# A change to a kernel

A Trainium2 kernel in Tile. Each change is traced through the code before it is run; then its result is given, and at the end why.

## The inputs

From the reference program:

~~~python
D_MODEL = 1024
BATCH = 1
SEQ = 2048
DEPTH = 1
DN_HEADS = 4
DN_HEAD_DIM = 128
DN_WIDTH = DN_HEADS * DN_HEAD_DIM
DN_QKV_WIDTH = 3 * DN_WIDTH
DN_CONV = 4
DN_CHUNK = 64
SWA_HEADS = 8
SWA_KV_HEADS = 2
SWA_HEAD_DIM = 64
SWA_GROUP = SWA_HEADS // SWA_KV_HEADS
SWA_WIDTH = SWA_HEADS * SWA_HEAD_DIM
SWA_KV_WIDTH = SWA_KV_HEADS * SWA_HEAD_DIM
WINDOW = 128
SWA_BLOCK = 128
REL_BUCKETS = 32
REL_MAX_DIST = 128
N_BRANCHES = 2
D_FF = ((8 * D_MODEL // 3 + 255) // 256) * 256
D_IN = DN_QKV_WIDTH + DN_WIDTH + 2 * DN_HEADS + SWA_WIDTH + 2 * SWA_KV_WIDTH + N_BRANCHES * D_MODEL
EPS = 1e-6
kernel_name = "hybrid_gdn_swa_gated_merge"
_drawn_inputs = setup_inputs
def setup_inputs(seed: int = 0) -> dict:
    key = jax.random.key(seed)
    ks = jax.random.split(key, 20)
    f32 = jnp.float32
    L = DEPTH
    def nrm(k, shape, scale):
        return jax.random.normal(k, shape, f32) * scale
    dt = jnp.exp(jax.random.uniform(ks[5], (L, DN_HEADS), f32, math.log(1e-3), math.log(1e-1)))
    return {
        "x": nrm(ks[0], (BATCH, SEQ, D_MODEL), 1.0),
        "attn_norm": 1.0 + nrm(ks[1], (L, D_MODEL), 0.02),
        "w_in": nrm(ks[2], (L, D_MODEL, D_IN), D_MODEL ** -0.5),
        "dn_conv": nrm(ks[3], (L, DN_CONV, DN_QKV_WIDTH), DN_CONV ** -0.5),
        "dn_a_log": jnp.log(jax.random.uniform(ks[4], (L, DN_HEADS), f32, 1.0, 16.0)),
        "dn_dt_bias": dt + jnp.log(-jnp.expm1(-dt)),
        "dn_out_norm": 1.0 + nrm(ks[6], (L, DN_HEAD_DIM), 0.02),
        "swa_q_norm": 1.0 + nrm(ks[7], (L, SWA_HEAD_DIM), 0.02),
        "swa_k_norm": 1.0 + nrm(ks[8], (L, SWA_HEAD_DIM), 0.02),
        "swa_sinks": nrm(ks[9], (L, SWA_HEADS), 0.5),
        "rel_bias": nrm(ks[10], (REL_BUCKETS, SWA_HEADS), 0.1),
        "w_branch_dn": nrm(ks[11], (L, DN_WIDTH, D_MODEL), DN_WIDTH ** -0.5),
        "w_branch_swa": nrm(ks[12], (L, SWA_WIDTH, D_MODEL), SWA_WIDTH ** -0.5),
        "w_out": nrm(ks[13], (L, D_MODEL, D_MODEL), D_MODEL ** -0.5),
        "ffn_norm": 1.0 + nrm(ks[14], (L, D_MODEL), 0.02),
        "w_gate": nrm(ks[15], (L, D_MODEL, D_FF), D_MODEL ** -0.5),
        "w_up": nrm(ks[16], (L, D_MODEL, D_FF), D_MODEL ** -0.5),
        "w_down": nrm(ks[17], (L, D_FF, D_MODEL), D_FF ** -0.5),
    }
def setup_inputs(seed=0):
    import zlib
    import numpy as np
    out = dict(_drawn_inputs(seed))
    spreads = {}
    factors = {'attn_norm': 4.384,
     'dn_out_norm': 8.0,
     'swa_q_norm': 8.0,
     'swa_k_norm': 8.0,
     'swa_sinks': 200.0,
     'rel_bias': 24.277,
     'ffn_norm': 13.859}
    for name, (base, spread) in spreads.items():
        noise = np.random.default_rng([zlib.crc32(name.encode()), seed]).standard_normal(out[name].shape)
        drawn = base * np.exp(spread * noise) if base else spread * noise
        out[name] = __import__('jax').numpy.asarray(drawn.astype(out[name].dtype))
    for name, factor in factors.items():
        out[name] = (out[name] * factor).astype(out[name].dtype)
    return out
~~~

## The kernel

This version passes the check below.

~~~python
from contextlib import ExitStack
import numpy as np
import concourse.bass as bass
import concourse.tile as tile
from concourse import mybir
from concourse._compat import with_exitstack
F32 = mybir.dt.float32
F32R = mybir.dt.float32r
I32 = mybir.dt.int32
AF = mybir.ActivationFunctionType
ALU = mybir.AluOpType
AX = mybir.AxisListType
P = 128
S = 2048
D = 1024
KT = D // P
TB = 512
NT = TB // P
NB = S // TB
NH = 4
NQ = 8
DH = 64
DFF = 2816
NF = DFF // P
FSPLIT = (4, 4, 4, 4, 4, 2)
NU = 73
EPS = 1e-6
NEG = -1e30
C_ID, C_SL, C_U, C_BS, C_M16, C_M32, C_M64 = range(7)
C_BLK = 7
C_I16 = 8 * P
NCST = 8 * P + 16
KEYS = (
    [("dn", h, ty) for h in range(NH) for ty in range(4)] + [("sq", u) for u in range(4)]
    + [("g", m, a) for m in range(KT) for a in range(2)] + [("br", a, j) for a in range(2) for j in range(KT // 2)]
    + [("wo", hf, u) for hf in range(2) for u in range(4)]
    + [("up", f, a) for f in range(NF) for a in range(2)]
    + [("down", part, hf, u) for part in range(len(FSPLIT)) for hf in range(2) for u in range(FSPLIT[part] // 2)])
UNITS = {k: i for i, k in enumerate(KEYS)}
class Emitter:
    def __init__(self, ctx, tc, ins, out, nblocks):
        self.tc, self.nc, self.out = tc, tc.nc, out
        self.__dict__.update(ins)
        self.nblocks = nblocks
        pool = lambda name, bufs, **kw: ctx.enter_context(tc.tile_pool(name=name, bufs=bufs, **kw))
        self.cp = pool("const", 1)
        self.tp = pool("tiny", 2)
        self.wp = pool("w", 3)
        self.up = pool("u", NU)
        self.pacc = pool("acc", 4, space=bass.MemoryType.PSUM)
        self.paux = pool("aux", 4, space=bass.MemoryType.PSUM)
        self.nsub = 0
        self.pool_subs = 0
    def u(self, shape, dt=F32, name="u"):
        return self.up.tile([P] + list(shape), dt, name=name, tag="u")
    def pair(self, name):
        return [self.u([TB], F32R, name=name) for _ in range(2)]
    def tiny(self, shape, name, bufs=2):
        return self.tp.tile([P] + list(shape), F32, name=name, tag=name, bufs=bufs)
    def acc(self):
        return self.pacc.tile([P, TB], F32, name="acc", tag="acc")
    def aux(self):
        return self.paux.tile([P, TB], F32, name="aux", tag="aux")
    def weights(self, key, a):
        nc = self.nc
        n = a * 264 if key[0] == "skv" else 1024
        src = self.w_skv[key[1]] if key[0] == "skv" else self.w_all[UNITS[key]]
        raw = self.wp.tile([P, 1056], F32, name="wraw", tag="wraw")
        nc.sync.dma_start(out=raw[:, :n], in_=src)
        hl = []
        for j in range(2):
            hi = self.wp.tile([P, 528], F32R, name="whi", tag="whi", bufs=5)
            lo = self.wp.tile([P, 528], F32R, name="wlo", tag="wlo", bufs=5)
            r = raw[:, j * n // 2:(j + 1) * n // 2]
            nc.scalar.activation(hi[:, :n // 2], r, AF.Copy)
            self.nsub += 1
            eng = nc.gpsimd if self.pool_subs and self.nsub % self.pool_subs == 0 else nc.vector
            eng.tensor_tensor(out=lo[:, :n // 2], in0=r, in1=hi[:, :n // 2], op=ALU.subtract)
            hl.append([t[:, :n // 2].rearrange("p (a m) -> p a m", a=a // 2) for t in (hi, lo)])
        h = a // 2
        return lambda k: (hl[k // h][0][:, k % h], hl[k // h][1][:, k % h])
    def mm3(self, ps, lh, ll, rh, rl, first, last):
        mm = self.nc.tensor.matmul
        mm(ps, lh, rh, start=first, stop=False)
        mm(ps, lh, rl, start=False, stop=False)
        mm(ps, ll, rh, start=False, stop=last)
    def chan_gemm(self, ps, w, acts, k0=0):
        n = len(acts)
        for k, a in enumerate(acts):
            self.mm3(ps, *w(k0 + k), a[0], a[1], k == 0, k == n - 1)
            if k % 2 == 1:
                yield
    def tok_mm(self, ps, a, ts, wk, first, last):
        mm = self.nc.tensor.matmul
        mm(ps, a[0][:, ts], wk[0], start=first, stop=False)
        mm(ps, a[1][:, ts], wk[0], start=False, stop=False)
        mm(ps, a[0][:, ts], wk[1], start=False, stop=last)
    def rsqrt(self, y, x, t):
        v = self.nc.vector
        yi, xi = y.bitcast(I32), x.bitcast(I32)
        v.tensor_scalar(out=yi, in0=xi, scalar1=1, scalar2=None, op0=ALU.logical_shift_right)
        v.tensor_scalar(out=yi, in0=yi, scalar1=-1.0, scalar2=float(0x5F3759DF), op0=ALU.mult, op1=ALU.add)
        for _ in range(3):
            v.tensor_tensor(out=t, in0=y, in1=y, op=ALU.mult)
            v.scalar_tensor_tensor(out=t, in0=t, scalar=-0.5, in1=x, op0=ALU.mult, op1=ALU.mult)
            v.scalar_tensor_tensor(out=y, in0=t, scalar=1.5, in1=y, op0=ALU.add, op1=ALU.mult)
    def setup(self):
        nc, cp = self.nc, self.cp
        self.c = cp.tile([P, NCST], F32, name="cst_sb")
        nc.scalar.dma_start(out=self.c, in_=self.cst)
        cm = lambda i: self.c[:, i * P:(i + 1) * P]
        self.ident = cm(C_ID)
        self.sl, self.um, self.bs = cm(C_SL), cm(C_U), cm(C_BS)
        self.mlev = [cm(C_M16), cm(C_M32), cm(C_M64)]
        self.i16 = self.c[:, C_I16:C_I16 + 16]
        self.blk = cp.tile([P, P], F32R, name="blk")
        nc.scalar.activation(self.blk, cm(C_BLK), AF.Copy)
        self.g1 = cp.tile([P, KT], F32, name="g1")
        self.g2 = cp.tile([P, KT], F32, name="g2")
        self.cw = cp.tile([P, 12, 4], F32, name="cw")
        self.og = cp.tile([P, 1], F32, name="og")
        self.qkg = cp.tile([P, 2], F32, name="qkg")
        self.hp = cp.tile([P, 2, NH], F32, name="hp")
        self.snk = cp.tile([P, NQ], F32, name="snk")
        nc.scalar.dma_start(out=self.g1, in_=self.attn_norm)
        nc.scalar.dma_start(out=self.g2, in_=self.ffn_norm)
        nc.scalar.dma_start(out=self.cw, in_=self.conv)
        nc.scalar.dma_start(out=self.og, in_=self.out_gain)
        nc.scalar.dma_start(out=self.qkg, in_=self.qk_gain)
        nc.scalar.dma_start(out=self.hp, in_=self.head_par.partition_broadcast(P))
        nc.scalar.dma_start(out=self.snk, in_=self.sinks.partition_broadcast(P))
        nc.vector.tensor_scalar(out=self.og, in0=self.og, scalar1=0.5, scalar2=None, op0=ALU.mult)
        self.qg = cp.tile([P, 1], F32, name="qg")
        nc.vector.scalar_tensor_tensor(out=self.qg, in0=self.qkg[:, 0:1], scalar=DH ** -0.5,
                                       in1=self.qkg[:, 1:2], op0=ALU.mult, op1=ALU.mult)
        self.nea = cp.tile([P, NH], F32, name="nea")
        nc.scalar.activation(self.nea, self.hp[:, 0], AF.Exp)
        nc.vector.tensor_scalar(out=self.nea, in0=self.nea, scalar1=-1.0, scalar2=None, op0=ALU.mult)
        self.ccar = cp.tile([P, 12, 3], F32, name="ccar")
        nc.vector.memset(self.ccar, 0.0)
        self.state = cp.tile([P, NH, P], F32, name="state")
        nc.vector.memset(self.state, 0.0)
        self.kcar = cp.tile([P, 2, 2, P], F32R, name="kcar")
        self.vcar = cp.tile([P, P], F32, name="vcar")
        rb = self.u([8], name="rb")
        nc.scalar.dma_start(out=rb[0:33, :], in_=self.rel_bias)
        oh = self.u([384], name="oh")
        nc.scalar.dma_start(out=oh[0:33, :], in_=self.onehot)
        ps = self.aux()
        nc.tensor.matmul(ps[0:8, 0:384], rb[0:33, :], oh[0:33, :], start=True, stop=True)
        tab = self.u([384], name="tab")
        nc.vector.tensor_copy(out=tab[0:8, :], in_=ps[0:8, 0:384])
        anti = self.u([P], name="anti")
        nc.scalar.dma_start(out=anti, in_=self.flip)
        self.bias = cp.tile([P, NQ, 2 * P], F32, name="bias")
        bt = [self.u([2, 2 * P], name="bt") for _ in range(4)]
        for h in range(NQ):
            row = tab[h:h + 1, :]
            src = bass.AP(tensor=row.tensor, offset=row.offset, ap=[list(row.ap[0]), [1, P], [1, 2 * P]])
            nc.scalar.dma_start(out=bt[h // 2][:, h % 2, :], in_=src)
        for i in range(4):
            ps = self.aux()
            nc.tensor.matmul(ps, anti, bt[i], start=True, stop=True)
            nc.scalar.activation(self.bias[:, 2 * i:2 * i + 2, :], ps, AF.Copy)
    def norm_stats(self, xs, xns, nm):
        nc, v = self.nc, self.nc.vector
        for t in range(NT):
            st = self.tiny([4], nm, bufs=4)
            for hf in range(2):
                jk = self.u([TB], name="jk")
                nc.scalar.activation(jk, xs[t][hf], AF.Square, accum_out=st[:, hf:hf + 1])
            v.tensor_tensor(out=st[:, 0:1], in0=st[:, 0:1], in1=st[:, 1:2], op=ALU.add)
            v.tensor_scalar(out=st[:, 0:1], in0=st[:, 0:1], scalar1=1.0 / D, scalar2=EPS, op0=ALU.mult, op1=ALU.add)
            self.rsqrt(st[:, 1:2], st[:, 0:1], st[:, 2:3])
            for hf in range(2):
                v.tensor_scalar(out=xns[t][hf], in0=xs[t][hf], scalar1=st[:, 1:2], scalar2=None, op0=ALU.mult)
            yield
    def norm_T(self, xns, gain):
        nc = self.nc
        hs = []
        for k in range(KT):
            ps = self.aux()
            for t in range(NT):
                nc.tensor.transpose(ps[:, t * P:(t + 1) * P], xns[t][k // 4][:, (k % 4) * P:(k % 4 + 1) * P], self.ident)
            h = self.pair("h")
            g = gain[:, k:k + 1]
            nc.scalar.activation(h[0], ps, AF.Copy, scale=g)
            nc.vector.scalar_tensor_tensor(out=h[1], in0=ps, scalar=g, in1=h[0], op0=ALU.mult, op1=ALU.subtract)
            hs.append(h)
            yield
        return hs
    def load_x(self, b):
        xs = []
        for t in range(NT):
            r = slice(b * TB + t * P, b * TB + (t + 1) * P)
            xt = [self.u([TB], name="x") for _ in range(2)]
            for hf in range(2):
                self.nc.scalar.dma_start(out=xt[hf], in_=self.x[r, hf * TB:(hf + 1) * TB])
            xs.append(xt)
        return xs
    def norm1(self, b):
        xs = self.load_x(b)
        yield from self.norm_stats(xs, xs, "st1")
        return (yield from self.norm_T(xs, self.g1))
    def skv(self, b, hs):
        nc, v = self.nc, self.nc.vector
        r = type("R", (), {})()
        accs = [self.acc() for _ in range(NT)]
        for half in range(2):
            w = self.weights(("skv", half), 4)
            for j in range(2):
                for t in range(NT):
                    for k in range(2 * j, 2 * j + 2):
                        self.tok_mm(accs[t][:, 0:264], hs[half * 4 + k], slice(t * P, (t + 1) * P), w(k),
                                    half == 0 and k == 0, half == 1 and k == 3)
                yield
        kr = self.u([NT, 2, DH], name="kr")
        vt = self.u([NT, P], name="vt")
        ba = self.tiny([NT, 8], "ba")
        for t in range(NT):
            nc.scalar.activation(ba[:, t], accs[t][:, 256:264], AF.Copy)
            nc.scalar.activation(kr[:, t].rearrange("p a d -> p (a d)"), accs[t][:, 0:128], AF.Copy)
            v.tensor_copy(out=vt[:, t], in_=accs[t][:, 128:256])
        r.vt = vt
        yield
        ksq = self.u([NT, 2, DH], name="ksq")
        nc.scalar.activation(ksq, kr, AF.Square)
        st = self.tiny([3, NT * 2], "kst")
        v.tensor_reduce(out=st[:, 0], in_=ksq.rearrange("p t a d -> p (t a) d"), axis=AX.X, op=ALU.add)
        v.tensor_scalar(out=st[:, 0], in0=st[:, 0], scalar1=1.0 / DH, scalar2=EPS, op0=ALU.mult, op1=ALU.add)
        self.rsqrt(st[:, 1], st[:, 0], st[:, 2])
        yield
        r.kth, r.ktl = [], []
        for a in range(2):
            kn = self.u([NT, 2, DH], name="kn")
            rs = st[:, 1].rearrange("p (t a) -> p t a", a=2)[:, :, a].unsqueeze(2).broadcast_to([P, NT, DH])
            for d in range(2):
                v.tensor_tensor(out=kn[:, :, d], in0=kr[:, :, a], in1=rs, op=ALU.mult)
            ps = self.aux()
            for t in range(NT):
                nc.tensor.transpose(ps[:, t * P:(t + 1) * P], kn[:, t].rearrange("p e d -> p (e d)"), self.ident)
            kh, kl = self.pair("kt")
            nc.scalar.activation(kh, ps, AF.Copy)
            v.tensor_tensor(out=kl, in0=ps, in1=kh, op=ALU.subtract)
            r.kth.append(kh)
            r.ktl.append(kl)
        yield
        N16 = [P, NT, NH]
        be = self.tiny([NT, NH], "be")
        nc.scalar.activation(be, ba[:, :, 0:4], AF.Tanh, scale=0.5)
        v.tensor_scalar(out=be, in0=be, scalar1=0.5, scalar2=0.5, op0=ALU.mult, op1=ALU.add)
        w = self.tiny([4, NT, NH], "spw")
        xa, uu, zz, rr = (w[:, i] for i in range(4))
        v.tensor_tensor(out=xa, in0=ba[:, :, 4:8], in1=self.hp[:, 1].unsqueeze(1).broadcast_to(N16), op=ALU.add)
        v.scalar_tensor_tensor(out=uu, in0=xa, scalar=-1.0, in1=xa, op0=ALU.mult, op1=ALU.min)
        nc.scalar.activation(uu, uu, AF.Exp)
        v.tensor_scalar(out=zz, in0=uu, scalar1=2.0, scalar2=None, op0=ALU.add)
        v.reciprocal(out=zz, in_=zz)
        v.tensor_tensor(out=zz, in0=zz, in1=uu, op=ALU.mult)
        v.tensor_tensor(out=uu, in0=zz, in1=zz, op=ALU.mult)
        v.tensor_scalar(out=rr, in0=uu, scalar1=2.0 / 15, scalar2=2.0 / 13, op0=ALU.mult, op1=ALU.add)
        for n in (11, 9, 7, 5, 3, 1):
            v.tensor_tensor(out=rr, in0=rr, in1=uu, op=ALU.mult)
            v.tensor_scalar(out=rr, in0=rr, scalar1=2.0 / n, scalar2=None, op0=ALU.add)
        v.tensor_tensor(out=rr, in0=rr, in1=zz, op=ALU.mult)
        v.scalar_tensor_tensor(out=rr, in0=xa, scalar=0.0, in1=rr, op0=ALU.max, op1=ALU.add)
        g = self.tiny([NH, NT], "g")
        v.tensor_tensor(out=g, in0=rr.rearrange("p t h -> p h t"),
                        in1=self.nea.unsqueeze(2).broadcast_to([P, NH, NT]), op=ALU.mult)
        bt = self.tiny([NH, NT], "beta")
        v.tensor_copy(out=bt, in_=be.rearrange("p t h -> p h t"))
        ps = self.aux()
        gf = g.rearrange("p h t -> p (h t)")
        nc.tensor.matmul(ps[:, 0:16], self.um, gf, start=True, stop=True)
        nc.tensor.matmul(ps[:, 16:32], self.sl, gf, start=True, stop=True)
        eg = self.tiny([4, NH, NT], "eg")
        egf = eg.rearrange("p a h t -> p a (h t)")
        nc.scalar.activation(egf[:, 0:2], ps[:, 0:32].rearrange("p (a n) -> p a n", a=2), AF.Exp)
        v.tensor_tensor(out=egf[:, 2], in0=egf[:, 0], in1=egf[:, 1], op=ALU.mult)
        v.tensor_scalar(out=egf[:, 3], in0=egf[:, 0], scalar1=-1.0, scalar2=None, op0=ALU.mult)
        r.g, r.beta, r.eg = g, bt, eg
        yield
        return r
    def sq(self, b, hs):
        nc, v = self.nc, self.nc.vector
        accs = [self.acc() for _ in range(NT)]
        for u in range(4):
            w = self.weights(("sq", u), 2)
            for t in range(NT):
                for k in range(2):
                    self.tok_mm(accs[t], hs[u * 2 + k], slice(t * P, (t + 1) * P), w(k),
                                u == 0 and k == 0, u == 3 and k == 1)
                yield
        self.qt = [self.u([NQ, DH], name="qr") for _ in range(NT)]
        st = self.tiny([3, NT * NQ], "qst")
        for t in range(NT):
            nc.scalar.activation(self.qt[t].rearrange("p h d -> p (h d)"), accs[t], AF.Copy)
            qs = self.u([NQ, DH], name="qs")
            nc.scalar.activation(qs, self.qt[t], AF.Square)
            v.tensor_reduce(out=st[:, 0, t * NQ:(t + 1) * NQ], in_=qs, axis=AX.X, op=ALU.add)
            yield
        v.tensor_scalar(out=st[:, 0], in0=st[:, 0], scalar1=1.0 / DH, scalar2=EPS, op0=ALU.mult, op1=ALU.add)
        self.rsqrt(st[:, 1], st[:, 0], st[:, 2])
        for t in range(NT):
            rs = st[:, 1, t * NQ:(t + 1) * NQ].unsqueeze(2).broadcast_to([P, NQ, DH])
            v.tensor_tensor(out=self.qt[t], in0=self.qt[t], in1=rs, op=ALU.mult)
        yield
    def swa_tile(self, b, t, ys):
        nc, v = self.nc, self.nc.vector
        first = b == 0 and t == 0
        qn = self.qt[t]
        qT = [self.u([4, P], F32R, name="qT") for _ in range(2)]
        ps = self.aux().rearrange("p (h q) -> p h q", h=4)
        for hp in range(4):
            nc.tensor.transpose(ps[:, hp], qn[:, 2 * hp:2 * hp + 2].rearrange("p a d -> p (a d)"), self.ident)
        half = (slice(0, 64), slice(64, 128))
        for e in range(2):
            x, y = half[e], half[1 - e]
            nc.scalar.activation(qT[e][x], ps[x], AF.Copy, scale=self.qg[x])
            v.scalar_tensor_tensor(out=qT[e][y], in0=ps[x], scalar=self.qg[x], in1=qT[e][x],
                                   op0=ALU.mult, op1=ALU.subtract)
        yield
        blocks = [1] if first else [0, 1]
        pts = []
        for a in range(2):
            Ls = []
            st = self.tiny([4, 4], "ast")
            mx, den, nm, es = (st[:, i] for i in range(4))
            cs = slice(P, 2 * P) if first else slice(0, 2 * P)
            for e in range(2):
                ps = self.aux().rearrange("p (h k) -> p h k", h=2)
                L = self.u([2, 2 * P], name="L")
                Ls.append(L)
                for i in range(2):
                    for kb in blocks:
                        o = ps[:, i, kb * P:(kb + 1) * P]
                        kh, kl = self.keys(t, kb, a)
                        q, x = qT[e][:, a * 2 + i], half[e]
                        nc.tensor.matmul(o, q, kh, start=True, stop=False)
                        nc.tensor.matmul(o, q[x], kl[x], start=False, stop=True)
                for i in range(2):
                    h = 2 * i + e
                    v.tensor_tensor_reduce(out=L[:, i, cs], in0=ps[:, i, cs], in1=self.bias[:, a * 4 + h, cs],
                                           op0=ALU.add, op1=ALU.max, scale=1.0, scalar=-3e38,
                                           accum_out=mx[:, h:h + 1])
            yield
            sk = self.snk[:, a * 4:(a + 1) * 4]
            v.tensor_tensor(out=mx, in0=mx, in1=sk, op=ALU.max)
            v.tensor_scalar(out=nm, in0=mx, scalar1=-1.0, scalar2=None, op0=ALU.mult)
            v.tensor_tensor(out=es, in0=sk, in1=mx, op=ALU.subtract)
            nc.scalar.activation(es, es, AF.Exp)
            for h in range(4):
                L = Ls[h % 2][:, h // 2, cs]
                nc.scalar.activation(L, L, AF.Exp, bias=nm[:, h:h + 1], accum_out=den[:, h:h + 1])
            yield
            v.tensor_tensor(out=den, in0=den, in1=es, op=ALU.add)
            v.reciprocal(out=den, in_=den)
            for h in range(4):
                L = Ls[h % 2][:, h // 2, cs]
                v.tensor_scalar(out=L, in0=L, scalar1=den[:, h:h + 1], scalar2=None, op0=ALU.mult)
            yield
            pT = {}
            for kb in blocks:
                pT[kb] = self.u([4 * P], name="pT")
                ps = self.aux()
                for h in range(4):
                    nc.tensor.transpose(ps[:, h * P:(h + 1) * P], Ls[h % 2][:, h // 2, kb * P:(kb + 1) * P], self.ident)
                if kb:
                    nc.scalar.activation(pT[kb], ps, AF.Copy)
                else:
                    v.tensor_copy(out=pT[kb], in_=ps)
            pts.append(pT)
            yield
        ps = self.aux()
        for kb in blocks:
            for a in range(2):
                vv = self.vcar if (kb == 0 and t == 0) else self.kv.vt[:, t - 1 + kb]
                nc.tensor.matmul(ps[a * 64:(a + 1) * 64], vv[:, a * DH:(a + 1) * DH], pts[a][kb],
                                 start=kb == blocks[0], stop=kb == 1)
        for g in range(4):
            (nc.scalar.copy if g % 2 else v.tensor_copy)(out=ys[g][:, t * P:(t + 1) * P], in_=ps[:, g * P:(g + 1) * P])
        yield
    def keys(self, t, kb, a):
        j = t - 1 + kb
        if j < 0:
            return self.kcar[:, 0, a], self.kcar[:, 1, a]
        ks = slice(j * P, (j + 1) * P)
        return self.kv.kth[a][:, ks], self.kv.ktl[a][:, ks]
    def swa(self, b, ys):
        for t in range(NT):
            yield from self.swa_tile(b, t, ys)
        gp = self.nc.gpsimd
        for a in range(2):
            gp.tensor_copy(out=self.kcar[:, 0, a], in_=self.kv.kth[a][:, 3 * P:])
            gp.tensor_copy(out=self.kcar[:, 1, a], in_=self.kv.ktl[a][:, 3 * P:])
        gp.tensor_copy(out=self.vcar, in_=self.kv.vt[:, 3])
    def dn_proj(self, hs, hd):
        nc, v, gp = self.nc, self.nc.vector, self.nc.gpsimd
        r = type("R", (), {})()
        self.dn[hd] = r
        r.st = st = self.tiny([10, NT], "dst", bufs=6)
        r.s2 = []
        for ty in range(3):
            ch = hd * 3 + ty
            w = self.weights(("dn", hd, ty), 8)
            ps = self.acc()
            yield from self.chan_gemm(ps, w, hs)
            xr = self.u([TB + 4], name="xr")
            gp.tensor_copy(out=xr[:, 0:3], in_=self.ccar[:, ch])
            nc.scalar.activation(xr[:, 3:3 + TB], ps, AF.Copy)
            gp.tensor_copy(out=self.ccar[:, ch], in_=xr[:, TB:TB + 3])
            cv = self.u([TB], name="cv")
            nc.scalar.activation(cv, ps, AF.Copy, scale=self.cw[:, ch, 3:4])
            for j in range(3):
                v.scalar_tensor_tensor(out=cv, in0=xr[:, j:j + TB], scalar=self.cw[:, ch, j:j + 1],
                                       in1=cv, op0=ALU.mult, op1=ALU.add)
            th = self.u([TB], name="th")
            nc.scalar.activation(th, cv, AF.Tanh, scale=0.5)
            v.scalar_tensor_tensor(out=cv, in0=th, scalar=1.0, in1=cv, op0=ALU.add, op1=ALU.mult)
            r.s2.append(cv)
            yield
            ps = self.aux()
            for c in range(NT):
                nc.tensor.transpose(ps[:, c * P:(c + 1) * P], cv[:, c * P:(c + 1) * P], self.ident)
            pv = ps.rearrange("p (c d) -> p c d", c=NT)
            if ty < 2:
                jk = self.u([NT, P], name="jk")
                for c in range(NT):
                    nc.scalar.activation(jk[:, c], pv[:, c], AF.Square, accum_out=st[:, ty, c:c + 1])
            if ty == 1:
                x2, y2, t2 = st[:, 0:2], st[:, 2:4], st[:, 6:8]
                v.tensor_scalar(out=x2, in0=x2, scalar1=4 * EPS, scalar2=None, op0=ALU.add)
                self.rsqrt(y2, x2, t2)
                v.scalar_tensor_tensor(out=st[:, 4], in0=st[:, 1], scalar=0.5, in1=st[:, 3],
                                       op0=ALU.mult, op1=ALU.mult)
                v.tensor_tensor(out=t2, in0=y2, in1=y2, op=ALU.mult)
                v.tensor_tensor(out=st[:, 1], in0=st[:, 7], in1=self.kv.beta[:, hd], op=ALU.mult)
                v.tensor_tensor(out=st[:, 5], in0=st[:, 1], in1=self.kv.eg[:, 1, hd], op=ALU.mult)
                v.tensor_scalar(out=st[:, 0], in0=st[:, 6], scalar1=1.0 / (P * P), scalar2=None, op0=ALU.mult)
                v.tensor_scalar(out=st[:, 2], in0=st[:, 2], scalar1=P ** -0.5, scalar2=None, op0=ALU.mult)
                r.kd = self.u([NT, P], name="kd")
                v.tensor_tensor(out=r.kd, in0=pv, in1=st[:, 5].unsqueeze(2).broadcast_to([P, NT, P]), op=ALU.mult)
            if ty == 2:
                r.vb = self.u([NT, P], name="vb")
                v.tensor_tensor(out=r.vb, in0=pv, in1=st[:, 4].unsqueeze(2).broadcast_to([P, NT, P]), op=ALU.mult)
                r.s2.pop()
            yield
    def dn_z(self, hs, hd):
        nc, v = self.nc, self.nc.vector
        w = self.weights(("dn", hd, 3), 8)
        ps = self.acc()
        yield from self.chan_gemm(ps, w, hs)
        gz = self.u([TB], name="gz")
        nc.scalar.activation(gz, ps, AF.Tanh, scale=0.5)
        v.scalar_tensor_tensor(out=gz, in0=gz, scalar=1.0, in1=ps, op0=ALU.add, op1=ALU.mult)
        self.dn[hd].gz = gz
    def dn_core(self, hd, ys):
        nc, v, gp = self.nc, self.nc.vector, self.nc.gpsimd
        r = self.dn[hd]
        st = r.st
        q2, k2 = r.s2
        eg = self.kv.eg[:, :, hd]
        bc4 = lambda m: m.unsqueeze(1).broadcast_to([P, NT, P])
        gu = self.u([NT, P], name="gu")
        gp.tensor_tensor(out=gu, in0=bc4(self.um),
                         in1=self.kv.g[:, hd].unsqueeze(2).broadcast_to([P, NT, P]), op=ALU.mult)
        ps = self.aux()
        nc.tensor.matmul(ps, self.sl, gu, start=True, stop=True)
        em = self.u([NT, P], name="em")
        nc.scalar.activation(em.rearrange("p c n -> p (c n)"), ps, AF.Exp)
        gp.tensor_tensor(out=em, in0=em, in1=bc4(self.um), op=ALU.mult)
        yield
        B = self.u([NT, P], name="B")
        QE = self.u([NT, P], name="QE")
        for dst, src in ((B, k2), (QE, q2)):
            ps = self.aux()
            for c in range(NT):
                cs = slice(c * P, (c + 1) * P)
                nc.tensor.matmul(ps[:, cs], k2[:, cs], src[:, cs], start=True, stop=True)
            for c in range(NT):
                v.scalar_tensor_tensor(out=dst[:, c], in0=ps[:, c * P:(c + 1) * P], scalar=st[:, 1, c:c + 1],
                                       in1=em[:, c], op0=ALU.mult, op1=ALU.mult)
            yield
        rr = self.tiny([NT, 16], "rr")
        tmp = self.tiny([NT, 15], "rtmp")
        v.tensor_copy(out=rr, in_=self.i16.unsqueeze(1).broadcast_to([P, NT, 16]))
        bm = self.u([NT, 8, 16], name="bm")
        v.tensor_tensor(out=bm.rearrange("p c a b -> p c (a b)"), in0=B, in1=bc4(self.bs), op=ALU.mult)
        bc = self.tiny([NT, 16], "bc")
        v.tensor_reduce(out=bc, in_=bm.rearrange("p c a b -> p c b a"), axis=AX.X, op=ALU.add)
        bch = self.tp.tile([P, 2, NT, 16], F32R, name="bch", tag="bch")
        v.tensor_copy(out=bch[:, 0], in_=bc)
        v.tensor_tensor(out=bch[:, 1], in0=bc, in1=bch[:, 0], op=ALU.subtract)
        yield
        bbs = []
        for c2 in range(2):
            ps = self.aux()
            for q in range(2):
                e = self.u([2, 16, 16], F32R, name="be")
                gp.tensor_tensor(out=e, in0=bch[:, q, 2 * c2:2 * c2 + 2].unsqueeze(2).broadcast_to([P, 2, 16, 16]),
                                 in1=self.i16.unsqueeze(1).unsqueeze(3).broadcast_to([P, 2, 16, 16]), op=ALU.mult)
                nc.tensor.matmul(ps, self.blk, e, start=q == 0, stop=q == 1)
            bb = self.u([2, 16, 16], name="bb")
            nc.scalar.activation(bb.rearrange("p c a b -> p (c a b)"), ps, AF.Copy)
            bbs.append(bb)
            yield
        for k in range(15):
            n = 15 - k
            for c2 in range(2):
                v.tensor_tensor(out=tmp[:, 2 * c2:2 * c2 + 2, 0:n], in0=bbs[c2][:, :, k, k + 1:],
                                in1=rr[:, 2 * c2:2 * c2 + 2, k:k + 1].broadcast_to([P, 2, n]), op=ALU.mult)
            v.tensor_tensor(out=rr[:, :, k + 1:], in0=rr[:, :, k + 1:], in1=tmp[:, :, 0:n], op=ALU.subtract)
            if k % 5 == 4:
                yield
        R = self.u([NT, P], name="R")
        T = self.u([NT, P], name="T")
        v.tensor_tensor(out=R.rearrange("p c (a b) -> p c a b", a=8),
                        in0=rr.unsqueeze(2).broadcast_to([P, NT, 8, 16]),
                        in1=self.blk.bitcast(F32).rearrange("p (a b) -> p a b", a=8).unsqueeze(1).broadcast_to([P, NT, 8, 16]),
                        op=ALU.mult)
        ps = self.aux()
        for c in range(NT):
            nc.tensor.transpose(ps[:, c * P:(c + 1) * P], R[:, c], self.ident)
        nc.scalar.activation(T.rearrange("p c n -> p (c n)"), ps, AF.Copy)
        yield
        Rf, Tf = (z.rearrange("p c n -> p (c n)") for z in (R, T))
        for lev in range(3):
            W = self.u([NT, P], name="W")
            bl = self.u([NT, P], name="bl")
            gp.tensor_tensor(out=bl, in0=B, in1=bc4(self.mlev[lev]), op=ALU.mult)
            ps = self.aux()
            for c in range(NT):
                nc.tensor.matmul(ps[:, c * P:(c + 1) * P], bl[:, c], T[:, c], start=True, stop=True)
            nc.scalar.activation(W.rearrange("p c n -> p (c n)"), ps, AF.Copy)
            yield
            pr = self.aux()
            for c in range(NT):
                nc.tensor.matmul(pr[:, c * P:(c + 1) * P], W[:, c], R[:, c], start=True, stop=True)
            if lev < 2:
                pt = self.aux()
                for c in range(NT):
                    nc.tensor.matmul(pt[:, c * P:(c + 1) * P], R[:, c], W[:, c], start=True, stop=True)
            v.tensor_tensor(out=Rf, in0=Rf, in1=pr, op=ALU.subtract)
            if lev < 2:
                v.tensor_tensor(out=Tf, in0=Tf, in1=pt, op=ALU.subtract)
            yield
        O = self.u([NT, P], name="O")
        S_ = self.state[:, hd]
        for c in range(NT):
            cs = slice(c * P, (c + 1) * P)
            ps = self.aux().rearrange("p (a n) -> p a n", a=4)
            nc.tensor.matmul(ps[:, 0], k2[:, cs], S_, start=True, stop=True)
            nc.tensor.matmul(ps[:, 1], q2[:, cs], S_, start=True, stop=True)
            v.scalar_tensor_tensor(out=r.vb[:, c], in0=ps[:, 0], scalar=eg[:, 3, c:c + 1],
                                   in1=r.vb[:, c], op0=ALU.mult, op1=ALU.add)
            nc.scalar.activation(O[:, c], ps[:, 1], AF.Copy, scale=eg[:, 0, c:c + 1])
            yield
            pw = self.aux()
            nc.tensor.matmul(pw[:, 0:P], R[:, c], r.vb[:, c], start=True, stop=True)
            w = self.tp.tile([P, P], F32, name="wv", tag="wv", bufs=4)
            nc.scalar.activation(w, pw[:, 0:P], AF.Copy)
            yield
            pn = self.aux().rearrange("p (a n) -> p a n", a=4)
            nc.tensor.matmul(pn[:, 0], r.kd[:, c], w, start=True, stop=True)
            nc.tensor.matmul(pn[:, 1], QE[:, c], w, start=True, stop=True)
            v.scalar_tensor_tensor(out=S_, in0=S_, scalar=eg[:, 2, c:c + 1], in1=pn[:, 0],
                                   op0=ALU.mult, op1=ALU.add)
            v.tensor_tensor(out=O[:, c], in0=O[:, c], in1=pn[:, 1], op=ALU.add)
            yield
        jk = self.u([NT, P], name="jk")
        for c in range(NT):
            nc.scalar.activation(jk[:, c], O[:, c], AF.Square, accum_out=st[:, 6, c:c + 1])
        v.tensor_tensor(out=st[:, 6], in0=st[:, 6], in1=st[:, 0], op=ALU.mult)
        v.tensor_scalar(out=st[:, 6], in0=st[:, 6], scalar1=EPS, scalar2=None, op0=ALU.add)
        self.rsqrt(st[:, 7], st[:, 6], st[:, 8])
        v.tensor_tensor(out=st[:, 7], in0=st[:, 7], in1=st[:, 2], op=ALU.mult)
        yield
        v.tensor_tensor(out=O, in0=O, in1=st[:, 7].unsqueeze(2).broadcast_to([P, NT, P]), op=ALU.mult)
        ps = self.aux()
        for c in range(NT):
            nc.tensor.transpose(ps[:, c * P:(c + 1) * P], O[:, c], self.ident)
        while not hasattr(r, "gz"):
            yield
        yf = r.gz
        v.scalar_tensor_tensor(out=yf, in0=ps, scalar=self.og, in1=r.gz, op0=ALU.mult, op1=ALU.mult)
        y = self.pair("ydn")
        nc.scalar.activation(y[0], yf, AF.Copy)
        v.tensor_tensor(out=y[1], in0=yf, in1=y[0], op=ALU.subtract)
        ys[hd] = y
        yield
    def gates(self, hs, ysw, m):
        nc, v = self.nc, self.nc.vector
        G = [self.u([TB], name="G") for _ in range(2)]
        for a in range(2):
            w = self.weights(("g", m, a), 8)
            ps = self.acc()
            yield from self.chan_gemm(ps, w, hs)
            nc.scalar.activation(G[a], ps, AF.Tanh, scale=0.5)
        if m % 2 == 0:
            self.wbr = self.weights(("br", 1, m // 2), 8)
        ps = self.acc()
        yield from self.chan_gemm(ps, self.wbr, ysw, k0=4 * (m % 2))
        v.scalar_tensor_tensor(out=G[1], in0=G[1], scalar=1.0, in1=ps, op0=ALU.add, op1=ALU.mult)
        self.G[m] = G
    def merge(self, ydn, m):
        nc, v = self.nc, self.nc.vector
        G = self.G.pop(m)
        if m % 2 == 0:
            self.wbr = self.weights(("br", 0, m // 2), 8)
        ps = self.acc()
        yield from self.chan_gemm(ps, self.wbr, ydn, k0=4 * (m % 2))
        v.scalar_tensor_tensor(out=G[0], in0=G[0], scalar=1.0, in1=ps, op0=ALU.add, op1=ALU.mult)
        v.tensor_tensor(out=G[0], in0=G[0], in1=G[1], op=ALU.add)
        mt = self.pair("mt")
        nc.scalar.activation(mt[0], G[0], AF.Copy, scale=0.5)
        v.scalar_tensor_tensor(out=mt[1], in0=G[0], scalar=0.5, in1=mt[0], op0=ALU.mult, op1=ALU.subtract)
        self.mt[m] = mt
    def tok_gemm(self, key, acts, consume):
        n = len(acts)
        for half in range(2):
            accs = [self.acc() for _ in range(NT)]
            for u in range(n // 2):
                w = self.weights(key + (half, u), 2)
                for t in range(NT):
                    for k in range(2):
                        self.tok_mm(accs[t], acts[u * 2 + k], slice(t * P, (t + 1) * P), w(k),
                                    u == 0 and k == 0, u == n // 2 - 1 and k == 1)
                    yield
            for t in range(NT):
                consume(half, t, accs[t])
    def ffn_up(self, hs, f):
        nc, v = self.nc, self.nc.vector
        w = self.weights(("up", f, 0), 8)
        pg = self.acc()
        yield from self.chan_gemm(pg, w, hs)
        th = self.u([TB], name="th")
        nc.scalar.activation(th, pg, AF.Tanh, scale=0.5)
        v.scalar_tensor_tensor(out=th, in0=th, scalar=1.0, in1=pg, op0=ALU.add, op1=ALU.mult)
        w = self.weights(("up", f, 1), 8)
        pu = self.acc()
        yield from self.chan_gemm(pu, w, hs)
        v.tensor_tensor(out=th, in0=th, in1=pu, op=ALU.mult)
        a = self.pair("a")
        nc.scalar.activation(a[0], th, AF.Copy, scale=0.5)
        v.scalar_tensor_tensor(out=a[1], in0=th, scalar=0.5, in1=a[0], op0=ALU.mult, op1=ALU.subtract)
        return a
    def split(self, f):
        hl = self.pair("sp")
        self.nc.scalar.activation(hl[0], f, AF.Copy)
        self.nc.vector.tensor_tensor(out=hl[1], in0=f, in1=hl[0], op=ALU.subtract)
        return hl
    def swa_start(self, b, hs):
        self.kv = yield from self.skv(b, hs)
        yield from self.sq(b, hs)
        self.ysw = [self.u([TB], name="ysw") for _ in range(4)]
        return self.swa(b, self.ysw)
    def mixer(self, b, hs, swa):
        self.dn, self.G, self.mt = {}, {}, {}
        ydn = {}
        sides = [[swa, R_SWA, 0.0]] if swa else []
        def dense():
            for hd in range(NH):
                yield from self.dn_proj(hs, hd)
                sides.append([self.dn_core(hd, ydn), R_CORE, 0.0])
                if hd:
                    yield from self.dn_z(hs, hd - 1)
            yield from self.dn_z(hs, NH - 1)
            ysw = [self.split(f) for f in self.ysw]
            del self.ysw
            for m in range(KT):
                yield from self.gates(hs, ysw, m)
        weave(dense(), sides)
        yd = [ydn[h] for h in range(NH)]
        for m in range(KT):
            run(self.merge(yd, m))
    def block(self, b, hs, swa):
        nc, v = self.nc, self.nc.vector
        self.pool_subs = 2
        self.mixer(b, hs, swa)
        del hs
        nxt = None
        more = b + 1 < self.nblocks
        x1 = self.load_x(b)
        if more:
            nxt = run(self.norm1(b + 1))
        def addx(half, t, ps):
            v.tensor_tensor(out=x1[t][half], in0=x1[t][half], in1=ps, op=ALU.add)
        run(self.tok_gemm(("wo",), [self.mt.pop(m) for m in range(KT)], addx))
        xns = [[self.u([TB], name="xn") for _ in range(2)] for _ in range(NT)]
        run(self.norm_stats(x1, xns, "st2"))
        h2 = run(self.norm_T(xns, self.g2))
        del xns
        sides = []
        if more:
            swa = run(self.swa_start(b + 1, nxt))
            sides.append([swa, R_FSWA, 0.0])
        def ffn():
            f = 0
            for part, nf in enumerate(FSPLIT):
                acts = []
                for _ in range(nf):
                    acts.append((yield from self.ffn_up(h2, f)))
                    f += 1
                last = part == len(FSPLIT) - 1
                def addf(half, t, ps):
                    addx(half, t, ps)
                    if last:
                        r = slice(b * TB + t * P, b * TB + (t + 1) * P)
                        nc.scalar.dma_start(out=self.out[r, half * TB:(half + 1) * TB], in_=x1[t][half])
                yield from self.tok_gemm(("down", part), acts, addf)
        weave(ffn(), sides)
        return nxt
R_SWA = 0.5
R_CORE = 0.6
R_FSWA = 0.2
def run(g):
    while True:
        try:
            next(g)
        except StopIteration as e:
            return e.value
def weave(dense, sides):
    def step():
        for s in list(sides):
            s[2] += s[1]
            while s[2] >= 1 and s in sides:
                s[2] -= 1
                try:
                    next(s[0])
                except StopIteration:
                    sides.remove(s)
    for _ in dense:
        step()
    while sides:
        step()
@with_exitstack
def layer(ctx: ExitStack, tc: tile.TileContext, ins, out, nblocks=NB):
    e = Emitter(ctx, tc, ins, out, nblocks)
    e.setup()
    hs = run(e.norm1(0))
    swa = run(e.swa_start(0, hs))
    for b in range(nblocks):
        hs = e.block(b, hs, swa if b == 0 else None)
def shape_consts():
    j = np.arange(P)[:, None]
    i = np.arange(P)[None, :]
    blk = (i // 16) == (j // 16)
    mats = [i == j, j > i, j <= i, blk & (j < i)]
    for b in (16, 32, 64):
        mats.append((i // (2 * b) == j // (2 * b)) & ((j // b) % 2 == 0) & ((i // b) % 2 == 1))
    mats.append(blk)
    cst = np.concatenate([m.astype(np.float32) for m in mats] + [(j % 16 == np.arange(16)[None, :]).astype(np.float32)], axis=1)
    flip = (i == P - 1 - j).astype(np.float32)
    dist = 255 - np.arange(384)
    n = np.maximum(dist, 0)
    nf = np.maximum(n, 1).astype(np.float32)
    large = 16 + (np.log(nf / np.float32(16)) / np.float32(np.log(8.0)) * np.float32(16)).astype(np.int32)
    bucket = np.where(n < 16, n, np.minimum(large, 31))
    ok = (dist >= 0) & (dist < 128)
    oh = np.zeros((33, 384), np.float32)
    oh[bucket[ok], np.nonzero(ok)[0]] = 1.0
    oh[32, ~ok] = NEG
    return cst, flip, oh
def layout(inputs):
    g = {k: np.asarray(v) for k, v in inputs.items()}
    w = g["w_in"][0]
    def chan(mat, cols):
        return mat[:, cols].reshape(-1, P, len(cols)).transpose(1, 0, 2)
    def toks(mat, half, rows):
        m = mat[rows, half * 512:(half + 1) * 512]
        return m.reshape(-1, P, 512).transpose(1, 0, 2)
    rng = lambda a, n=P: np.arange(a, a + n)
    skv_cols = np.concatenate([rng(2568), rng(2696), rng(2048, 8)])
    w_skv = w[:, skv_cols].reshape(2, 4, P, 264).transpose(0, 2, 1, 3).reshape(2, P, 1056)
    wa, wb = g["w_branch_dn"][0], g["w_branch_swa"][0]
    wb = wb[np.concatenate([rng((kv * 4 + q) * DH, DH) for q in range(4) for kv in range(2)])]
    wg, wu, wd = g["w_gate"][0], g["w_up"][0], g["w_down"][0]
    def unit(kind, *i):
        if kind == "dn":
            return chan(w, rng((0, 512, 1024, 1536)[i[1]] + i[0] * P))
        if kind == "sq":
            return w[i[0] * 256:(i[0] + 1) * 256, 2056:2568].reshape(2, P, 512).transpose(1, 0, 2)
        if kind == "g":
            return chan(w, rng(2824 + i[1] * D + i[0] * P))
        if kind == "br":
            return np.concatenate([chan((wa, wb)[i[0]], rng((2 * i[1] + e) * P)) for e in range(2)], axis=1)
        if kind == "wo":
            return toks(g["w_out"][0], i[0], rng(i[1] * 256, 256))
        if kind == "up":
            return chan((wg, wu)[i[1]], rng(i[0] * P))
        f0 = sum(FSPLIT[:i[0]]) + 2 * i[2]
        return toks(wd, i[1], rng(f0 * P, 256))
    w_all = np.ascontiguousarray(np.stack([np.ascontiguousarray(unit(*k)).reshape(P, 1024) for k in KEYS]))
    cst, flip, oh = shape_consts()
    col = lambda v: np.ascontiguousarray(v.reshape(KT, P).T)
    conv = g["dn_conv"][0].reshape(4, 3, NH, P).transpose(3, 2, 1, 0).reshape(P, 12, 4)
    dup = lambda v: np.concatenate([v, v])[:, None]
    rb = np.concatenate([g["rel_bias"], np.ones((1, NQ), np.float32)])
    return {
        "x": g["x"][0], "w_skv": np.ascontiguousarray(w_skv), "w_all": w_all, "cst": cst, "flip": flip,
        "onehot": oh, "attn_norm": col(g["attn_norm"][0]), "ffn_norm": col(g["ffn_norm"][0]),
        "conv": np.ascontiguousarray(conv), "out_gain": g["dn_out_norm"][0][:, None].copy(),
        "qk_gain": np.concatenate([dup(g["swa_q_norm"][0]), dup(g["swa_k_norm"][0])], axis=1),
        "head_par": np.stack([g["dn_a_log"][0], g["dn_dt_bias"][0]]), "sinks": g["swa_sinks"][0],
        "rel_bias": np.ascontiguousarray(rb),
    }
_ORDER = ["x", "w_skv", "w_all", "cst", "flip", "onehot", "attn_norm", "ffn_norm", "conv", "out_gain",
          "qk_gain", "head_par", "sinks", "rel_bias"]
def kernel(**inputs):
    import concourse.bacc as _bacc
    import concourse.tile as _tile
    from concourse.bass_utils import run_bass_kernel_spmd as _run
    nc = _bacc.Bacc("TRN2", target_bir_lowering=False, num_devices=1)
    arrays, args = {}, {}
    host = layout(inputs)
    for name in _ORDER:
        a = np.ascontiguousarray(host[name])
        arrays[f"in_{name}"] = a
        args[name] = nc.dram_tensor(f"in_{name}", a.shape, mybir.dt.from_np(a.dtype), kind="ExternalInput").ap()
    out = nc.dram_tensor("out_0", (S, D), F32, kind="ExternalOutput").ap()
    with _tile.TileContext(nc) as tc:
        layer(tc, args, out)
    r = _run(nc, [arrays], core_ids=[0])
    return r.results[0]["out_0"].reshape(1, S, D)
~~~

## The check

Each version is built for the chip and then run in the instruction-level simulator with its race detector on. The run must end, and the outputs must be finite and agree with the reference within bounds. A version can fail by a data race, a semaphore race, a deadlock, NaN or inf, wrong values, a read of memory that it has not written, or a refusal by the build. The simulator fills memory that was never written with NaN and refuses most reads of bytes that still belong to an earlier tile. Tile gives a tile its slot at its first write; tiles of one tag take their slots in the order in which the code first writes them, while other ready work may be reordered; a deadlock over slots is found when the kernel is built.

## Change 1, to the kernel above

~~~diff
--- before.py
+++ after.py
@@ -23,7 +23,9 @@
 DFF = 2816
 NF = DFF // P
 FSPLIT = (4, 4, 4, 4, 4, 2)
-NU = 73
+NU = 64
+ND = 5
+HB = 4
 EPS = 1e-6
 NEG = -1e30
 C_ID, C_SL, C_U, C_BS, C_M16, C_M32, C_M64 = range(7)
@@ -47,12 +49,16 @@
         self.tp = pool("tiny", 2)
         self.wp = pool("w", 3)
         self.up = pool("u", NU)
+        self.dp = pool("d", ND)
+        self.bp = pool("b", 1)
         self.pacc = pool("acc", 4, space=bass.MemoryType.PSUM)
         self.paux = pool("aux", 4, space=bass.MemoryType.PSUM)
         self.nsub = 0
         self.pool_subs = 0
     def u(self, shape, dt=F32, name="u"):
         return self.up.tile([P] + list(shape), dt, name=name, tag="u")
+    def d(self, shape, dt=F32, name="d"):
+        return self.dp.tile([P] + list(shape), dt, name=name, tag="d")
     def pair(self, name):
         return [self.u([TB], F32R, name=name) for _ in range(2)]
     def tiny(self, shape, name, bufs=2):
@@ -69,8 +75,8 @@
         nc.sync.dma_start(out=raw[:, :n], in_=src)
         hl = []
         for j in range(2):
-            hi = self.wp.tile([P, 528], F32R, name="whi", tag="whi", bufs=5)
-            lo = self.wp.tile([P, 528], F32R, name="wlo", tag="wlo", bufs=5)
+            hi = self.wp.tile([P, 528], F32R, name="whi", tag="whi", bufs=HB)
+            lo = self.wp.tile([P, 528], F32R, name="wlo", tag="wlo", bufs=HB)
             r = raw[:, j * n // 2:(j + 1) * n // 2]
             nc.scalar.activation(hi[:, :n // 2], r, AF.Copy)
             self.nsub += 1
@@ -405,7 +411,7 @@
             w = self.weights(("dn", hd, ty), 8)
             ps = self.acc()
             yield from self.chan_gemm(ps, w, hs)
-            xr = self.u([TB + 4], name="xr")
+            xr = self.d([TB + 4], name="xr")
             gp.tensor_copy(out=xr[:, 0:3], in_=self.ccar[:, ch])
             nc.scalar.activation(xr[:, 3:3 + TB], ps, AF.Copy)
             gp.tensor_copy(out=self.ccar[:, ch], in_=xr[:, TB:TB + 3])
@@ -414,7 +420,7 @@
             for j in range(3):
                 v.scalar_tensor_tensor(out=cv, in0=xr[:, j:j + TB], scalar=self.cw[:, ch, j:j + 1],
                                        in1=cv, op0=ALU.mult, op1=ALU.add)
-            th = self.u([TB], name="th")
+            th = self.d([TB], name="th")
             nc.scalar.activation(th, cv, AF.Tanh, scale=0.5)
             v.scalar_tensor_tensor(out=cv, in0=th, scalar=1.0, in1=cv, op0=ALU.add, op1=ALU.mult)
             r.s2.append(cv)
@@ -424,7 +430,7 @@
                 nc.tensor.transpose(ps[:, c * P:(c + 1) * P], cv[:, c * P:(c + 1) * P], self.ident)
             pv = ps.rearrange("p (c d) -> p c d", c=NT)
             if ty < 2:
-                jk = self.u([NT, P], name="jk")
+                jk = self.d([NT, P], name="jk")
                 for c in range(NT):
                     nc.scalar.activation(jk[:, c], pv[:, c], AF.Square, accum_out=st[:, ty, c:c + 1])
             if ty == 1:
@@ -492,25 +498,27 @@
         v.tensor_copy(out=bch[:, 0], in_=bc)
         v.tensor_tensor(out=bch[:, 1], in0=bc, in1=bch[:, 0], op=ALU.subtract)
         yield
-        bbs = []
+        be = []
+        for q in range(2):
+            e = self.bp.tile([P, NT, 16, 16], F32R, name="be", tag="be", bufs=2)
+            gp.tensor_tensor(out=e, in0=bch[:, q].unsqueeze(2).broadcast_to([P, NT, 16, 16]),
+                             in1=self.i16.unsqueeze(1).unsqueeze(3).broadcast_to([P, NT, 16, 16]), op=ALU.mult)
+            be.append(e)
+        bb = self.bp.tile([P, NT, 16, 16], F32, name="bb", tag="bb", bufs=1)
+        yield
         for c2 in range(2):
             ps = self.aux()
+            sl = slice(2 * c2, 2 * c2 + 2)
             for q in range(2):
-                e = self.u([2, 16, 16], F32R, name="be")
-                gp.tensor_tensor(out=e, in0=bch[:, q, 2 * c2:2 * c2 + 2].unsqueeze(2).broadcast_to([P, 2, 16, 16]),
-                                 in1=self.i16.unsqueeze(1).unsqueeze(3).broadcast_to([P, 2, 16, 16]), op=ALU.mult)
-                nc.tensor.matmul(ps, self.blk, e, start=q == 0, stop=q == 1)
-            bb = self.u([2, 16, 16], name="bb")
-            nc.scalar.activation(bb.rearrange("p c a b -> p (c a b)"), ps, AF.Copy)
-            bbs.append(bb)
-            yield
+                nc.tensor.matmul(ps, self.blk, be[q][:, sl], start=q == 0, stop=q == 1)
+            nc.scalar.activation(bb[:, sl].rearrange("p c a b -> p (c a b)"), ps, AF.Copy)
+        yield
         for k in range(15):
             n = 15 - k
-            for c2 in range(2):
-                v.tensor_tensor(out=tmp[:, 2 * c2:2 * c2 + 2, 0:n], in0=bbs[c2][:, :, k, k + 1:],
-                                in1=rr[:, 2 * c2:2 * c2 + 2, k:k + 1].broadcast_to([P, 2, n]), op=ALU.mult)
+            v.tensor_tensor(out=tmp[:, :, 0:n], in0=bb[:, :, k, k + 1:], in1=rr[:, :, k:k + 1].broadcast_to([P, NT, n]),
+                            op=ALU.mult)
             v.tensor_tensor(out=rr[:, :, k + 1:], in0=rr[:, :, k + 1:], in1=tmp[:, :, 0:n], op=ALU.subtract)
-            if k % 5 == 4:
+            if k % 4 == 3:
                 yield
         R = self.u([NT, P], name="R")
         T = self.u([NT, P], name="T")
@@ -588,6 +596,11 @@
         v.tensor_tensor(out=y[1], in0=yf, in1=y[0], op=ALU.subtract)
         ys[hd] = y
         yield
+    def dn_cores(self, ys):
+        for hd in range(NH):
+            while hd not in self.dn or not hasattr(self.dn[hd], "vb"):
+                yield
+            yield from self.dn_core(hd, ys)
     def gates(self, hs, ysw, m):
         nc, v = self.nc, self.nc.vector
         G = [self.u([TB], name="G") for _ in range(2)]
@@ -659,16 +672,23 @@
         ydn = {}
         sides = [[swa, R_SWA, 0.0]] if swa else []
         def dense():
-            for hd in range(NH):
-                yield from self.dn_proj(hs, hd)
-                sides.append([self.dn_core(hd, ydn), R_CORE, 0.0])
-                if hd:
-                    yield from self.dn_z(hs, hd - 1)
-            yield from self.dn_z(hs, NH - 1)
+            yield from self.dn_proj(hs, 0)
+            sides.append([self.dn_cores(ydn), R_CORE, 0.0])
+            yield from self.dn_proj(hs, 1)
+            yield from self.dn_z(hs, 0)
             ysw = [self.split(f) for f in self.ysw]
             del self.ysw
-            for m in range(KT):
+            m = 0
+            for hd in range(2, NH):
+                for _ in range(GATES_AT):
+                    yield from self.gates(hs, ysw, m)
+                    m += 1
+                yield from self.dn_proj(hs, hd)
+                yield from self.dn_z(hs, hd - 1)
+            yield from self.dn_z(hs, NH - 1)
+            while m < KT:
                 yield from self.gates(hs, ysw, m)
+                m += 1
         weave(dense(), sides)
         yd = [ydn[h] for h in range(NH)]
         for m in range(KT):
@@ -711,7 +731,8 @@
         weave(ffn(), sides)
         return nxt
 R_SWA = 0.5
-R_CORE = 0.6
+R_CORE = 0.8
+GATES_AT = 2
 R_FSWA = 0.2
 def run(g):
     while True:
~~~

### Trace

1. Hunks in order.
   - Constants: `NU` 73 to 64, with `ND = 5` and `HB = 4` added.
   - Pools: new `d` (tag "d") and `b` (tags "be", "bb").
   - `weights`: `whi`/`wlo` go from 5 to 4 buffers.
   - `dn_proj`: `xr`, `th` and `jk` move from tag "u" to tag "d".
   - `dn_core`: the `be` tiles become two [P,4,16,16] tiles and `bb` one; the recurrence works on all four chunks; the yield test becomes `k % 4 == 3`.
   - New `dn_cores`, which runs the four cores in series.
   - `dense()`: the head loop is reordered, and `ysw = [self.split(f) for f in self.ysw]` moves from after every projection to after `dn_z(hs, 0)`.
   - Rates: `R_CORE` becomes 0.8, `GATES_AT = 2`, `R_SWA` stays 0.5.

2. Space. The old "u" slot was sized by `xr`, 516 × 4 = 2064 bytes, so 73 × 2064 = 150672. The new "u" maximum is 2048, so 64 × 2048 = 131072. Added: d is 5 × 2064 = 10320; b is 3 × 4 × 256 × 4 = 12288. Weights drop by 2 × 528 × 4 = 4224. The new sum is 131072 + 10320 + 12288 − 4224 = 149456, which is 1216 bytes below the old one before padding. Padding the five d slots adds a little, and it would have raised the old u slots too. The total does not grow.

3. Do four `whi` slots suffice? `weights` takes two per call. The longest hold is `self.wbr`, from `gates` m even to m odd: two slots. The gate weights of m+1 take the other two, and the second gate call waits for matmuls of the first, which are already written and need nothing later. `GATES_AT` = 2 means each pair closes before `dn_proj`. No cycle appears there.

4. The `d` tiles: `xr`, `th` and `jk` are each last used within their own `ty` trip, so five slots roll over. `xr[:, 0:3]` and `xr[:, 3:515]` are written before the reads `xr[:, j:j + TB]`, which end at column 514 at j = 2. Covered.

5. The `be`/`bb` rewrite. `e` is [P,4,16,16] on GpSimd from SBUF operands `bch[:, q]` and `self.i16`. `be[q][:, sl]` has 2 × 256 = 512 columns, one bank of `ps`. The copy to `bb[:, sl]` fills chunks 0–1, then 2–3. In the recurrence at k = 0, n = 15, `bb[:, :, 0, 1:]` is [P,4,15]; at k = 7 it is 8 wide; at k = 14 it is 1 wide, matching `tmp[:, :, 0:n]`. With one `bb` buffer, the next core writes only after this core's readers, and `dn_cores` emits cores serially. The values equal the old ones.

6. `dn_cores` start. Head 0 is started after its projection; later heads spin on `"vb"`, assigned in the `ty == 2` trip before that trip's last yield. `vb` is assigned just before its write, with no yield in between, so the write precedes the core's reads. `gz` is still awaited by `while not hasattr(r, "gz")`. Closed for these names.

7. Moved read: is every column of `self.ysw` written before `split` reads it? In block 0 the writer is the `swa` side: `layer` passes `swa if b == 0`, and `mixer` puts `[swa, R_SWA, 0.0]` in `sides`. `swa_start` only creates the `ysw` tiles and returns the unstarted generator. Each `ysw[g]` receives columns `t * P:(t + 1) * P` at the end of `swa_tile(b, t, ys)`.

8. Dense yields before the split, new order. `chan_gemm` with eight acts yields at k = 1, 3, 5, 7: four. `dn_proj` adds two per `ty`, so 3 × 6 = 18. `dn_z` gives 4. The sequence proj 0, proj 1, z 0 gives 18 + 18 + 4 = 40 yields. `weave` calls `step()` once after each, and `s[2] += s[1]` with 0.5 gives 20 `next` calls on `swa`.

9. Yields per `swa_tile`: one after `qT`; for each `a`, one after the logits, one after the exponentials, one after the normalisation, one after `pT`, so 8; one at the end. That is 10. The tenth `next` has written tile 0's columns 0:128; the twentieth has written tile 1's columns 128:256 and stops at its end yield. Tiles 2 and 3 need calls 21 to 40.

10. The old order gave 4 × 18 + 4 × 4 = 88 yields, 44 calls, which covers all 40; the moved line relied on that. Now, on resuming after the 40th yield, `split` emits `activation(hl[0], f, AF.Copy)` over all 512 columns and the subtract over 512 too. Columns 256:512 have no writer earlier in the code.

11. Could Tile's dependencies repair this? They follow program order: the later writes of tiles 2 and 3 become write-after-read on the split's reads, so the split cannot wait for them. In blocks 1 to 3 the side finishes in the FFN `weave`, whose `while sides: step()` drains it; only block 0 is affected, certainly on every schedule.

12. What those bytes hold: the `ysw` tile takes its slot at its first write, at the end of tile 0. Names under tag "u" first written before that: setup 8, x 8, jk 8, h 16, skv 9, sq 8, making 57; tile 0's `qT`, L and `pT` add 8, and the projection adds more. That exceeds 64, so slots have been recycled by then and the ysw slots are either recycled or never used; the bytes are stale or unwritten either way.

13. Slot pressure as another suspicion: near the split in block 0 a rough count of live u tiles is hs 16, kv 5, qt 2, ysw 4, split 8, two heads 9, core about 6, swa about 10, G 2, near 62 of 64. It is tight, but no cycle can be shown from it.

14. Ranking: the read of `ysw` columns 256:512 ahead of any write is certain and occurs early in block 0; a build-time slot deadlock is only possible. NaN propagation would follow the same read but comes second to it. The forecast is a refused read of bytes not yet written under that tile.

Verdict before the run: it reads memory that it has not written, or goes out of bounds (chance of passing: 3 in 100).

### Result

The version read memory that it had not written, or went out of bounds.

~~~text
RuntimeError: Attempt to read data for sbuf tensor ysw_701 (id: 121) accessed memory that's potentially conflicting with
  - bt_123 (line 59, id: 29)
~~~

## Trying a fix

Trace steps 7 to 10 found it. The refused read is of sbuf tensor ysw_701 (id 121); the unwritten bytes still belong to bt_123 (line 59, id 29), a `setup` tile of tag "u". The repair must supply `swa` calls 21 to 40 before `split`, so `R_SWA` rises.

~~~diff
--- before.py
+++ after.py
@@ -731,5 +731,5 @@
         weave(ffn(), sides)
         return nxt
-R_SWA = 0.5
+R_SWA = 1.0
 R_CORE = 0.8
 GATES_AT = 2
~~~

Forty dense yields now give forty `swa` calls, exactly four tiles of ten, so every `ysw` column is written before `split`; call 41 only adds carries. The margin is zero but exact. Live "u" tiles near the split come to about 49, against 64. The hidden risk is the FFN weave: 40 for `x1`, `h2` and `nxt`, 9 for up-projection and about 15 for the side, near 64. Passing is likelier than a slot deadlock. Chance of passing: 75 in 100.

The patched version passed the check.

The pass confirms that forty `swa` calls complete `ysw` before `split`, and that the slot deadlock named as a risk did not occur; the live-tile counts stay estimates, and no chip ran it. The patch cures the fault by supplying the missing calls; it does not make `split` wait for the side. It gives up the side's slower spread over the dense work, and it leaves no spare call: one dense yield fewer would reopen the fault. `run(swa)` before `weave` is another place, at the cost of that interleaving.

## Why change 1 failed

The rule is the stated check: most reads of bytes that still belong to an earlier tile are refused, and this one was. Tile tracks dependencies in traced order, so a write traced after `split` follows it. Before the change, the position of the `split` line behind all projections, at the rate 0.5, put every write ahead of it in traced order; no loop in `dense()` holds it back until the side has finished.

A chip would give wrong output (not run): the code makes `split` take stale values for tokens 256 to 511 of block 0.

The trace in hindsight. Steps 7 to 11 decided it, and recounted they hold.

The result settles step 12's open choice between recycled and never used: the slot was recycled.

Step 13 was a rough estimate, and its deadlock doubt did not come true in the build of the failing version. The patched version keeps `NU = 64` and built too, though it takes twice as many side calls per dense yield.

To carry over. When a consumer moves earlier in a generator that `weave` interleaves with a side producer, or the side's rate or the yields change, and no loop holds the consumer back until the producer is done, count the yields before it times the side's rate against the calls the producer needs for its last write.
